# A change to a kernel

A Trainium2 kernel in raw Bass. Each change is traced through the code before it is run; then its result is given, and at the end why.

## The inputs

From the reference program:

~~~python
D_MODEL = 1024
BATCH = 1
SEQ = 512
DEPTH = 1
DEC_BATCH = 8
DEC_SEQ = 4
PAST_LEN = 2048
PAGE_SIZE = 128
CONV_W = D_MODEL // 2
CONV_K = 3
HEAD_DIM = 64
N_HEADS = (D_MODEL // 2) // HEAD_DIM
N_KV = 2
GROUP = N_HEADS // N_KV
ATT_W = N_HEADS * HEAD_DIM
KV_W = N_KV * HEAD_DIM
WINDOW = 128
Q_BLOCK = WINDOW
ATT_SCALE = HEAD_DIM ** -0.5
N_BRANCH = 2
IN_W = 3 * CONV_W + ATT_W + 2 * KV_W + N_BRANCH * D_MODEL
N_EXPERTS = 32
TOP_K = 4
D_FF = D_MODEL
SWIGLU_ALPHA = 1.702
SWIGLU_LIMIT = 7.0
MOE_BLOCK = 128
PLE_DIM = 256
RMS_EPS = 1e-5
kernel_name = "hybrid_gated_conv_swa_moe_step"
_drawn_inputs = setup_inputs
def setup_inputs(seed: int = 0) -> dict:
    key = jax.random.key(seed)
    ks = jax.random.split(key, 32)
    f32 = jnp.float32
    wb = min(WINDOW, PAST_LEN)
    nrm = lambda k, shape, s: jax.random.normal(k, shape, f32) * s
    gain = lambda k, shape: 1.0 + 0.01 * jax.random.normal(k, shape, f32)
    return {
        "x_prompt": nrm(ks[0], (BATCH, SEQ, D_MODEL), 1.0),
        "x_sample": nrm(ks[1], (DEC_BATCH, DEC_SEQ, D_MODEL), 1.0),
        "state_conv": nrm(ks[2], (DEPTH, DEC_BATCH, CONV_K - 1, CONV_W), 0.5),
        "cache_k": nrm(ks[3], (DEPTH, DEC_BATCH, wb, N_KV, HEAD_DIM), 1.0),
        "cache_v": nrm(ks[4], (DEPTH, DEC_BATCH, wb, N_KV, HEAD_DIM), 1.0),
        "p_prompt": nrm(ks[5], (DEPTH, BATCH, SEQ, PLE_DIM), 1.0),
        "p_sample": nrm(ks[6], (DEPTH, DEC_BATCH, DEC_SEQ, PLE_DIM), 1.0),
        "g_mix": gain(ks[7], (DEPTH, D_MODEL)),
        "w_in": nrm(ks[8], (DEPTH, D_MODEL, IN_W), D_MODEL ** -0.5),
        "conv_w": nrm(ks[9], (DEPTH, CONV_K, CONV_W), CONV_K ** -0.5),
        "sinks": nrm(ks[10], (DEPTH, N_HEADS), 0.5),
        "w_branch": nrm(ks[11], (DEPTH, N_BRANCH, CONV_W, D_MODEL), CONV_W ** -0.5),
        "w_out": nrm(ks[12], (DEPTH, D_MODEL, D_MODEL), D_MODEL ** -0.5),
        "g_ffn": gain(ks[13], (DEPTH, D_MODEL)),
        "w_router": nrm(ks[14], (DEPTH, D_MODEL, N_EXPERTS), D_MODEL ** -0.5),
        "b_router": nrm(ks[15], (DEPTH, N_EXPERTS), 0.01),
        "w_up": nrm(ks[16], (DEPTH, N_EXPERTS, D_MODEL, 2 * D_FF), D_MODEL ** -0.5),
        "b_up": nrm(ks[17], (DEPTH, N_EXPERTS, 2 * D_FF), 0.01),
        "w_down": nrm(ks[18], (DEPTH, N_EXPERTS, D_FF, D_MODEL), D_FF ** -0.5),
        "b_down": nrm(ks[19], (DEPTH, N_EXPERTS, D_MODEL), 0.01),
        "g_ple": gain(ks[20], (DEPTH, D_MODEL)),
        "w_ple_gate": nrm(ks[21], (DEPTH, D_MODEL, D_MODEL), D_MODEL ** -0.5),
        "w_ple": nrm(ks[22], (DEPTH, PLE_DIM, D_MODEL), PLE_DIM ** -0.5),
        "g_final": gain(ks[23], (D_MODEL,)),
    }
def setup_inputs(seed=0):
    import zlib
    import numpy as np
    out = dict(_drawn_inputs(seed))
    spreads = {}
    factors = {'b_up': 8.0, 'b_down': 8.0, 'g_ple': 200.0, 'g_final': 196.224}
    for name, (base, spread) in spreads.items():
        noise = np.random.default_rng([zlib.crc32(name.encode()), seed]).standard_normal(out[name].shape)
        drawn = base * np.exp(spread * noise) if base else spread * noise
        out[name] = __import__('jax').numpy.asarray(drawn.astype(out[name].dtype))
    for name, factor in factors.items():
        out[name] = (out[name] * factor).astype(out[name].dtype)
    return out
~~~

## The kernel

This version passes the check below. Parts that the changes do not touch are left out, as marked.

~~~python
# ... lines 1 to 3 stand in the diff
from concourse import mybir
F32 = mybir.dt.float32
F32R = mybir.dt.float32r
I32 = mybir.dt.int32
U32 = mybir.dt.uint32
ALU = mybir.AluOpType
ACT = mybir.ActivationFunctionType
AX_X = mybir.AxisListType.X
P = 128
D = 1024
KT = D // P
SEQ = 512
NSEQ, TDEC = 8, 4
TS = NSEQ * TDEC
T = SEQ + TS
NT = 5
ROWS = [P, P, P, P, TS]
HALF = T // 2
CW = 512
# ... lines 23 to 27 left out
NEXP, TOPK = 32, 4
FF = D
# ... lines 30 to 35 stand in the diff
RAW_MIX, RAW = 4, 6
SPL_MIX, SPL = 2, 3
Z_CHUNKS = 9
PAIRS = 4
BR_CHUNKS = 3 * PAIRS
# ... lines 41 to 43 left out
UPC, DNC = 8, 4
BLK = UPC + DNC
PEEL = 3
MAXOVER = 16
NB = NEXP + MAXOVER
ROWS_DUMP = T + P
# ... lines 50 to 52 left out
TB = tiles_after(Z_CHUNKS + BR_CHUNKS - 1) + NT
# ... lines 54 to 56 left out
def build(nc, A, O):
    with ExitStack() as ctx:
        def sem(name):
            return ctx.enter_context(nc.semaphore(name))
        SB0 = (nc.sbuf_base + 31) // 32 * 32
        nc.alloc_sbuf_tensor("slab", [P, 212800 // 4], F32)
        def at(name, shape, dt, off):
            n = int(np.prod(shape[1:])) * 4
            assert off + n <= 212800, (name, off + n)
            return nc.alloc_sbuf_tensor_at(name, shape, dt, offset=SB0 + off)
        CB = CH * 4
        raw = [at(f"raw{s}", [P, CH], F32, (s if s < 4 else s + 4) * CB) for s in range(RAW)]
        wh = [at(f"wh{s}", [P, CH], F32R, (4 + s if s < 2 else 10) * CB) for s in range(SPL)]
        wl = [at(f"wl{s}", [P, CH], F32R, (6 + s if s < 2 else 11) * CB) for s in range(SPL)]
        XA, XB = 8 * CB, 10 * CB
        R0 = 12 * CB
        R1 = R0 + 2 * KT * T * 4
        R2 = R1 + 2 * KT * T * 4
# ... lines 75 to 80 left out
        brow = at("brow", [NEXP, 3 * D], F32, R1 + NT * D * 4)
# ... lines 82 to 91 left out
        S = at("S", [P, NH, 256], F32, XA)
# ... lines 93 to 115 left out
        hrow = at("hrow", [P, NT, D], F32, R0)
# ... lines 117 to 126 left out
        ev = at("ev", [P, NT, TOPK], F32, off); off += (NT * 16 + 31) // 32 * 32
        esum = at("esum", [P, NT], F32, off); off += (32 + 31) // 32 * 32
        ersum = at("ersum", [P, NT], F32, off); off += (32 + 31) // 32 * 32
        oneh = at("oneh", [P, NT * TOPK, NEXP], F32, off); off += (NT * TOPK * NEXP * 4 + 31) // 32 * 32
# ... lines 131 to 133 left out
        slot = at("slot", [P, NT * TOPK], F32, off); off += (NT * TOPK * 4 + 31) // 32 * 32
        mask = at("mask", [P, NT, NEXP], F32, off); off += (NT * NEXP * 4 + 31) // 32 * 32
        before = at("before", [P, NT, NEXP], F32, off); off += (NT * NEXP * 4 + 31) // 32 * 32
        all4 = at("all4", [P, 4, NEXP], F32, off); off += (4 * NEXP * 4 + 31) // 32 * 32
        over = at("over", [P, 2], F32, off); off += (32 + 31) // 32 * 32
        pos = at("pos", [P, 1], F32, off); off += (32 + 31) // 32 * 32
        oh16 = at("oh16", [P, MAXOVER], F32, off); off += (64 + 31) // 32 * 32
# ... lines 141 to 151 stand in the diff
        yrow = at("yrow", [P, D], F32, R1 + 24576)
        Bsel = at("Bsel", [P, NT * TOPK, NB], F32, R2)
        iota = at("iota", [P, P], F32, R2 + 3840)
        rank1 = at("rank1", [P, NT * TOPK, P], F32, R2 + 17920)
# ... lines 156 to 163 stand in the diff
        prow = at("prow", [P, NT, PLE], F32, R2)
        pTh = at("pTh", [P, 2, T], F32R, R2 + 5120)
        pTl = at("pTl", [P, 2, T], F32R, R2 + 9472)
        xnb = at("xnb", [P, 3, D], F32, R2 + 5120)
        gfin = at("gfin", [P, D], F32, R2)
        gple = at("gple", [P, D], F32, R0 + 20480)
        gate_h = [wh[2], wh[0], at("gate_h2", [P, CH], F32R, 3 * CB), wh[1]]
        gate_l = [wl[2], wl[0], at("gate_l2", [P, CH], F32R, 8 * CB), wl[1]]
        off = RC
        def small(name, shape, dt=F32):
            nonlocal off
            t = at(name, shape, dt, off)
            off += (int(np.prod(shape[1:])) * 4 + 31) // 32 * 32
            return t
        ident = small("ident", [P, P])
# ... lines 179 to 197 left out
        gcol = small("gcol", [P, NB + 1])
        sst = small("sst", [P, 2, 8])
        stdt = small("stdt", [P, 2, 8])
        rinvt = small("rinvt", [P, 2, 8])
        iug = small("iug", [P, 1], U32)
        ius = small("ius", [P, 1], U32)
        tri = at("tri", [P, P], F32, RC + 512)
        ones = at("ones", [P, P], F32, RC + 1024)
        code = at("code", [P, 3], F32, RC + 2176)
# ... lines 207 to 214 stand in the diff
            return ps[:, 2 * s:2 * s + 2, :].rearrange("p b n -> p (b n)")
        m_dram = nc.dram_tensor("m_rows", (T, D), F32, kind="Internal").ap()
        h_dram = nc.dram_tensor("h_rows", (ROWS_DUMP, D), F32, kind="Internal").ap()
        bs_dram = nc.dram_tensor("bias_parts", (NEXP, 2, 3 * D), F32, kind="Internal").ap()
# ... lines 219 to 221 left out
        tiles_done = sem("tiles_done")
# ... lines 223 to 225 left out
        br_in = sem("br_in")
# ... lines 227 to 229 left out
        b_rnd = sem("b_rnd")
# ... lines 231 to 244 left out
        zero_done = sem("zero_done")
# ... lines 246 to 272 left out
        wo_ev = sem("wo_ev")
# ... lines 274 to 279 left out
        r_step = sem("r_step")
# ... lines 281 to 283 left out
        rows_out = sem("rows_out")
        zrow_done = sem("zrow_done")
        pool_set = sem("pool_set")
        ent_done = sem("ent_done")
        rank_hot = sem("rank_hot")
        row_mm = sem("row_mm")
# ... lines 290 to 303 stand in the diff
        al_done = sem("al_done")
        y_done = sem("y_done")
# ... lines 306 to 335 left out
        def _(sp):
            for i in range(NT):
                src = A["x_prompt"][0, P * i:P * i + P] if i < 4 else A["x_sample"].rearrange("n t d -> (n t) d")
# ... lines 339 to 362 left out
            for c in range(RAW_MIX, NM):
                sp.wait_ge(split_done, c - RAW_MIX + 1)
                sp.dma_start(raw[c % RAW_MIX][:], A["w_mix"][c]).then_inc(landed[c % RAW_MIX], 16)
# ... lines 366 to 378 left out
            sp.wait_ge(tiles_done, tiles_after(Z_CHUNKS + BR_CHUNKS - 2))
            sp.dma_start(hrow[:, 0:4, :], A["x_prompt"][0].rearrange("(i p) d -> p i d", p=P)).then_inc(xr_in, 16)
            sp.dma_start(hrow[0:TS, 4, :], A["x_sample"].rearrange("n t d -> (n t) d")).then_inc(xr_in, 16)
            sp.wait_ge(tiles_done, tiles_after(Z_CHUNKS + BR_CHUNKS - 1))
            sp.dma_start(gffn[:], A["g_ffn"].broadcast_to([P, D])).then_inc(r_in, 16)
            sp.dma_start(wr[:], A["w_router"][0].rearrange("(k p) e -> p k e", p=P)).then_inc(r_in, 16)
            sp.dma_start(brt[:], A["b_router"].broadcast_to([P, NEXP])).then_inc(r_in, 16)
            for t, n in ((tri, "c_tri"), (ones, "c_ones"), (code, "c_code"), (io16, "c_io16"), (io32, "c_io32"),
                         (codeb, "c_codeb")):
                sp.dma_start(t[:], A[n]).then_inc(rc_in, 16)
            w_up = A["w_up"][0].rearrange("e (k p) n -> e k p n", p=P)
            w_dn = A["w_down"][0].rearrange("e (c j p) n -> e c p j n", j=2, p=P)
            for m in (3, 4, 5, 2):
# ... lines 392 to 398 stand in the diff
                    for m in range(2):
# ... lines 400 to 411 stand in the diff
            sp.wait_ge(tab_done, 1)
            end = sp.value_load(tabN[0:1, 0:1], min_val=NEXP, max_val=NEXP + MAXOVER)
            nb = sp.value_load(tabN[0:1, 1:2], min_val=NEXP - PEEL, max_val=NEXP + MAXOVER - PEEL) + PEEL
            def body(i, first):
# ... lines 416 to 429 stand in the diff
                    else:
                        src = w_dn[bass.ds(e_prev, 1), l - UPC].rearrange("e p j n -> (e p) j n")
                    dst = raw[l % RAW][:] if l < UPC else raw[l % RAW][:].rearrange("p (j n) -> p j n", j=2)
                    sp.dma_start(dst, src).then_inc(landed[l % RAW], 16)
            body(1, True)
            body(2, False)
            with sp.Fori(PEEL, end) as i:
                body(i, False)
# ... lines 438 to 445 stand in the diff
                             w_dn[bass.ds(e_prev, 1), l].rearrange("e p j n -> (e p) j n")).then_inc(landed[l % RAW], 16)
            for g in range(PLE_CHUNKS):
                s = (4 + g) % RAW
                sp.wait_ge(split_done, NM + 12 * nb + g - RAW + 1)
                sp.dma_start(raw[s][:], A["w_ple_chunks"][g]).then_inc(landed[s], 16)
            sp.dma_start(gple[:], A["g_ple"].broadcast_to([P, D])).then_inc(gf_in, 16)
            sp.wait_ge(tr_done, NT + 2)
            sp.dma_start(gfin[:], A["g_final"].rearrange("(a d) -> a d", a=1).broadcast_to([P, D])).then_inc(gf_in, 16)
            sp.wait_ge(scattered, 16 * nb)
            for i in range(NT):
                src = h_dram[P * i:P * i + ROWS[i]]
                sp.dma_start(hrow[0:ROWS[i], i, :], src).then_inc(hb_in[i], 16)
            for i in range(NT):
                sp.wait_ge(o_done, i + 1)
                if i < 4:
                    sp.dma_start(O["y_prompt"][0, P * i:P * i + P], hrow[:, i, :]).then_inc(out_done, 16)
                else:
                    sp.dma_start(O["y_sample"].rearrange("n t d -> (n t) d"), hrow[0:TS, 4, :]).then_inc(out_done, 16)
# ... lines 464 to 466 left out
            sp.wait_ge(kv_cp, 32)
        @block.gpsimd
# ... lines 469 to 475 stand in the diff
                nc.gpsimd.indirect_dma_start(xg[:], None, m_dram, bass.IndirectOffsetOnAxis(ap=iug[:, 0:1], axis=0),
                                             bounds_check=T - 1, oob_is_err=False).then_inc(gathered, 16)
            def scatter(i):
                pool.wait_ge(y_done, i + 1)
                nc.gpsimd.tensor_copy(ius[:], rowi[:, bass.ds(i, 1)]).then_inc(pool_set, 1)
# ... lines 481 to 487 stand in the diff
            end = pool.value_load(tabN[0:1, 0:1], min_val=NEXP, max_val=NEXP + MAXOVER)
            nb = pool.value_load(tabN[0:1, 1:2], min_val=NEXP - PEEL, max_val=NEXP + MAXOVER - PEEL) + PEEL
# ... lines 490 to 495 stand in the diff
                gather(i + 1)
                pool.wait_ge(scattered, 16 * i - 32)
# ... lines 498 to 503 left out
        def _(act):
            def round_chunk(s, slot, land):
                act.wait_ge(landed[s], land)
                nc.scalar.activation(wh[slot][:], raw[s][:], ACT.Copy).then_inc(rounded, 1)
            def round_mix(c):
                if c >= SPL_MIX:
                    act.wait_ge(tiles_done, tiles_after(c - SPL_MIX))
                round_chunk(c % RAW_MIX, c % SPL_MIX, 16 * mix_uses(c))
            def round_wo(g):
                c = Z_CHUNKS + BR_CHUNKS + g
                if g == 0:
                    act.wait_ge(tiles_done, tiles_after(c - SPL_MIX))
                elif g == 1:
                    act.wait_ge(conv_out, 32)
                elif g == 2:
                    act.wait_ge(tiles_done, tiles_after(c - SPL_MIX - 1))
# ... lines 520 to 522 left out
                nc.scalar.activation(wo_h[g][:], raw[c % RAW_MIX][:], ACT.Copy).then_inc(rounded, 1)
# ... lines 524 to 533 left out
            def x_high(i):
                act.wait_ge(tr_done, i + 1)
                r = ROWS[i]
                nc.scalar.activation(aTh[:, :, P * i:P * i + r],
                                     slot2(i % 3)[:, 0:KT * r].rearrange("p (k n) -> p k n", k=KT), ACT.Copy)\
# ... lines 539 to 542 left out
                x_stat(i)
                x_high(i - 1)
# ... lines 545 to 554 stand in the diff
                if n < 2:
                    ins = nc.scalar.activation(kvT[:, n, :].rearrange("p (b n) -> p b n", b=2), src, ACT.Copy)
                elif n < 6:
                    nc.scalar.activation(qTh[:, n - 2, 0:HALF], src[:, 0, :], ACT.Copy)
                    nc.scalar.activation(qTh[:, n - 2, HALF:], src[:, 1, 0:SEQ - HALF], ACT.Copy)
                    ins = nc.scalar.activation(qS[:, n - 2, :], src[:, 1, SEQ - HALF:HALF], ACT.Copy)
# ... lines 561 to 574 left out
            def probs(n):
                act.wait_ge(at_tr, n + 1)
                lo = 1 if n == 0 else 0
                nc.scalar.activation(PT[:, 0:8, :].rearrange("p (h k) q -> p h k q", k=2)[:, :, lo:, :],
                                     ps[:, 4:6, :].rearrange("p b (h k q) -> p (b h) k q", k=2, q=P)[:, :, lo:, :],
                                     ACT.Copy).then_inc(at_ea, 1)
            def mixed(n):
                act.wait_ge(at_pv, n + 1)
                nc.scalar.activation(yTh[:, CT:2 * CT, P * n:P * n + P],
                                     ps[:, 4, :].rearrange("p (j q) -> p j q", j=CT), ACT.Copy).then_inc(at_yh, 1)
# ... lines 585 to 639 left out
            for dp in range(PAIRS):
                c = Z_CHUNKS + 3 * dp
                for r in range(2):
                    for u in range(2):
# ... lines 644 to 649 left out
                        src = slot2(2 * r + u).rearrange("p (b n) -> p b n", b=2)[:, :, 0:HALF]
# ... lines 651 to 668 left out
            def moe_stat(i):
                r = ROWS[i]
                act.wait_ge(wo_ev, i + 1)
# ... lines 672 to 676 left out
            def m_copy(i):
# ... lines 678 to 680 left out
                nc.scalar.activation(mTf[:, i % 2, 0:KT * ROWS[i]], slot2(2)[:, 0:KT * ROWS[i]], ACT.Copy).then_inc(mtr_ev, 1)
# ... lines 682 to 687 left out
            nc.scalar.activation(ev[:], ev[:], ACT.Exp).then_inc(r_exp, 1)
            def round_pro(m):
                if m == 0:
                    act.wait_ge(tiles_done, TB)
                elif m >= 3:
                    act.wait_ge(tiles_done, TB + m - 2)
                round_chunk(pro_slot(m), (m + 1) % SPL, 16 * pro_use(m))
            def round_body(i, l):
                act.wait_ge(tiles_done, TB + 12 * i - 4 + l - SPL + 1)
                round_chunk(l % RAW, l % SPL, 32 * i + 16 * (used_body[l % RAW] + l // RAW - 1))
            def xh_copy(b, up_done):
                act.wait_ge(tx_done, b + 1)
# ... lines 700 to 709 stand in the diff
            def y_copy(b, chunk_done):
                act.wait_ge(tiles_done, chunk_done)
                nc.scalar.activation(yrow[:], slot2(2), ACT.Copy, scale=gcol[:, bass.ds(b, 1)]).then_inc(y_done, 1)
# ... lines 713 to 732 stand in the diff
                        y_copy(i - 2, TB + 12 * i - 4)
                    if l == 6:
# ... lines 735 to 748 stand in the diff
            for k in range(2):
                act.wait_ge(tr_done, NT + k + 1)
                nc.scalar.activation(pTh[:, k, :], slot2(k)[:, 0:T], ACT.Copy).then_inc(th_done, 1)
            ah_copy(nb - 1)
            for l in range(1, DNC):
                round_body(nb, l)
            def round_ple(g, dst):
# ... lines 756 to 758 left out
                nc.scalar.activation(dst[:], raw[slot][:], ACT.Copy).then_inc(rounded, 1)
            act.wait_ge(tiles_done, TB + 12 * nb - 2)
            round_ple(0, wh[1])
            act.wait_ge(tiles_done, TB + 12 * nb - 1)
# ... lines 763 to 768 left out
            def pp_copy(i):
                act.wait_ge(pp_mm, i + 1)
                nc.scalar.activation(pp[0:ROWS[i], i, :], slot2(PP_SLOT[i])[0:ROWS[i], :], ACT.Copy).then_inc(pp_ev, 1)
# ... lines 772 to 810 left out
        def _(dve):
# ... lines 812 to 892 left out
            def z_mult(n):
                dve.wait_ge(tiles_done, n + 1)
                src = slot2(n % 2).rearrange("p (b n) -> p b n", b=2)[:, :, 0:HALF]
# ... lines 896 to 932 left out
            def query_low(n):
                dve.wait_ge(zev_act, n + 1)
                src = slot2(n % 2).rearrange("p (b n) -> p b n", b=2)
# ... lines 936 to 1017 left out
            for dp in range(PAIRS):
# ... lines 1019 to 1025 left out
                for u in range(2):
# ... lines 1027 to 1029 left out
                    for r in range(2):
                        src = slot2(2 * u + r).rearrange("p (b n) -> p b n", b=2)[:, :, 0:HALF]
# ... lines 1032 to 1108 left out
            nc.vector.tensor_tensor(rank1[:, :, 0:NEXP].rearrange("p (i k) e -> p i k e", k=TOPK),
                                    oneh[:].rearrange("p (i k) e -> p i k e", k=TOPK), before_me, ALU.mult).then_inc(r_step, 1)
            dve.wait_ge(r_step, b + 5)
            nc.vector.tensor_reduce(rk0[:], rank1[:, :, 0:NEXP], AX_X, ALU.add).then_inc(r_step, 1)
# ... lines 1113 to 1115 left out
            nc.vector.tensor_scalar(oh16[:], io16[:], pos[:, 0:1], over[:, 0:1], ALU.is_equal, ALU.mult).then_inc(r_step, 1)
            nc.vector.tensor_scalar(lap[:], rk0[:], float(P), None, ALU.is_ge).then_inc(r_step, 1)
            for j in range(2, 5):
                dve.wait_ge(r_step, b + 7 + j)
                nc.vector.scalar_tensor_tensor(out=lap[:], in0=rk0[:], scalar=float(P * j), in1=lap[:], op0=ALU.is_ge,
                                               op1=ALU.add).then_inc(r_step, 1)
            dve.wait_ge(r_step, b + 12)
            nc.vector.scalar_tensor_tensor(out=key[:], in0=lap[:], scalar=float(NEXP), in1=topf[:].rearrange("p i k -> p (i k)"),
                                           op0=ALU.mult, op1=ALU.add).then_inc(r_step, 1)
# ... lines 1125 to 1128 left out
            nc.vector.tensor_scalar(blk[:, NEXP:NB], ps[:, 3, P:P + MAXOVER], -1.0, None, ALU.add).then_inc(r_step, 1)
# ... lines 1130 to 1134 left out
            nc.vector.tensor_tensor(entry[:, :, 0, :], Bsel[:], tok1[:].unsqueeze(2).broadcast_to(pairs), ALU.mult)
            gates = ev[:].rearrange("p i k -> p (i k)").unsqueeze(2).broadcast_to(pairs)
            nc.vector.tensor_tensor(entry[:, :, 1, :], Bsel[:], gates, ALU.mult).then_inc(ent_done, 1)
            dve.wait_ge(io_in, 16)
            for i in range(NT):
# ... lines 1140 to 1147 stand in the diff
            nc.vector.scalar_tensor_tensor(out=padi[:], in0=ps[:, 6, 0:NB], scalar=-1.0, in1=padi[:], op0=ALU.add, op1=ALU.add)\
              .then_inc(row_step, 1)
            dve.wait_ge(row_step, 3)
            nc.vector.tensor_copy(rowi[:, 0:NB], padi[:]).then_inc(row_step, 2)
# ... lines 1152 to 1154 left out
            nc.vector.tensor_scalar(tabN[:, 1:2], ps[0:1, 3, 64:65], float(NEXP - PEEL), None, ALU.add).then_inc(tab_done, 1)
# ... lines 1156 to 1158 left out
                split(NM + 12 * i - 4 + l + 1, l % RAW, l % SPL)
            def rows_low(b):
# ... lines 1161 to 1223 stand in the diff
                  .then_inc(tl_done, 1)
            act_low(nb - 1)
            for l in range(1, DNC):
                split_body(nb, l)
            def split_ple(g, hi, lo):
                dve.wait_ge(rounded, NM + 12 * nb + g + 1)
                nc.vector.tensor_tensor(lo[:], raw[(4 + g) % RAW][:], hi[:].bitcast(F32), ALU.subtract).then_inc(split_done, 1)
# ... lines 1231 to 1239 left out
            def n_rows(i):
# ... lines 1241 to 1244 left out
                nc.vector.scalar_tensor_tensor(out=xnb[0:r, i % 3, :], in0=hrow[0:r, i, :], scalar=scalar, in1=gple[0:r, :],
                                               op0=ALU.mult, op1=ALU.mult).then_inc(nrow, 1)
            def n_low(i):
                dve.wait_ge(nhi, i + 1)
                tok = slice(P * i, P * i + ROWS[i])
                nc.vector.tensor_tensor(nTl[:, :, tok], slot2(2)[:, 0:KT * ROWS[i]].rearrange("p (k n) -> p k n", k=KT),
                                        nTh[:, :, tok].bitcast(F32), ALU.subtract).then_inc(nlo, 1)
# ... lines 1252 to 1274 left out
        def _(pe):
            mmul = nc.tensor.matmul
# ... lines 1277 to 1519 left out
            mmul(out, ones[:], before[:].rearrange("p i e -> p (i e)"), start=False, stop=True).then_inc(rk_mm, 1)
            pe.wait_ge(r_step, R0S + ROUT * NT + 4)
            mmul(ps[:, 2, 0:1], tri[:], over[:, 0:1], start=True, stop=True).then_inc(rk_mm, 1)
# ... lines 1523 to 1527 left out
            def ta(i):
                pe.wait_ge(act_rows, 2 * i + 2)
                for k in range(KT):
                    ins = nc.tensor.transpose(slot2(3)[:, P * k:P * k + P], arow[:, P * k:P * k + P], ident[:])
                ins.then_inc(ta_done, 1)
# ... lines 1533 to 1553 stand in the diff
            mmul(ps[0:1, 3, 64:65], ones[:, 0:1], over[:, 0:1], start=True, stop=True)
            mmul(ps[:, 3, P:P + MAXOVER], codeb[:], oh16[:], start=True, stop=True).then_inc(rk_mm, 1)
            pe.wait_ge(ent_done, 1)
            for i in range(NT):
                r = ROWS[i]
                pe.wait_ge(rank_hot, i + 1)
                for k in range(TOPK):
                    n = TOPK * i + k
# ... lines 1562 to 1567 stand in the diff
            pe.wait_ge(b_rnd, 2)
# ... lines 1569 to 1585 stand in the diff
                        ta(i - 1)
                    if l == 7:
                        pe.wait_ge(al_done, i)
# ... lines 1589 to 1598 stand in the diff
            end = pe.value_load(tabN[0:1, 0:1], min_val=NEXP, max_val=NEXP + MAXOVER)
# ... lines 1600 to 1613 stand in the diff
                down_chunk(l, l % SPL)
            pe.wait_ge(split_done, NM + 12 * nb + 1)
            pe.wait_ge(tl_done, NT + 2)
            w_h = wh[1][:].rearrange("p (k n) -> p k n", k=2)
# ... lines 1618 to 1628 left out
            def n_turn(i):
# ... lines 1630 to 1632 left out
                else:
                    pe.wait_ge(y_done, nb)
# ... lines 1635 to 1666 left out
def kernel(**inputs):
# ... lines 1668 to 1677 left out
    cols = [k0 + rng] + [q0 + head[:256], q0 + head[256:]] + [b + rng for b in (CW, CW + 256, 2 * CW, 2 * CW + 256, 0, 256)]
# ... lines 1679 to 1693 left out
    A = {n: nc.dram_tensor(n, v.shape, mybir.dt.from_np(v.dtype), kind="ExternalInput").ap() for n, v in arrays.items()}
# ... lines 1695 to 1724 left out
~~~

## The check

Each version is built for the chip and then run in the instruction-level simulator with its race detector on. The run must end, and the outputs must be finite and agree with the reference within bounds. A version can fail by a data race, a semaphore race, a deadlock, NaN or inf, wrong values, a read of memory that it has not written, or a refusal by the build. The simulator fills memory that was never written with NaN and refuses most reads of bytes that still belong to an earlier tile.

## Change 1, to the kernel above

~~~diff
--- before.py
+++ after.py
@@ -1,3 +1,4 @@
+import math
 from contextlib import ExitStack
 import numpy as np
 import concourse.bass as bass
@@ -30,6 +31,7 @@
 PLE = 256
 EPS = 1e-5
 ALPHA, LIMIT = 1.702, 7.0
+SILU_MAX = ALPHA * LIMIT / (1.0 + math.exp(-ALPHA * LIMIT))
 SLOPE = [2.0 ** (-8.0 * (h + 1) / NH) for h in range(NH)]
 CH = 2048
 PP_SLOT = [0, 1, 3, 0, 1]
@@ -141,11 +143,10 @@
         tabE = at("tabE", [1, 64], I32, off); off += (256 + 31) // 32 * 32
         tabN = at("tabN", [1, 8], I32, off); off += (32 + 31) // 32 * 32
         assert off <= R1
-        xTh = at("xTh", [P, KT, P], F32R, R0)
-        xTl = at("xTl", [P, KT, P], F32R, R0 + 4096)
-        xg = at("xg", [P, D], F32, R0 + 8192)
+        xTh = at("xTh", [P, KT, P], F32R, R2 + 17920)
+        xTl = at("xTl", [P, KT, P], F32R, R2 + 22016)
+        xg = at("xg", [P, D], F32, R2 + 26112)
         gl = at("gl", [P, 2, FF], F32, R1)
-        sgm = at("sgm", [P, FF], F32, R1 + 8192)
         arow = at("arow", [P, FF], F32, R1 + 12288)
         acTh = at("acTh", [P, KT, P], F32R, R1 + 16384)
         acTl = at("acTl", [P, KT, P], F32R, R1 + 20480)
@@ -156,8 +157,12 @@
         entry = at("entry", [P, NT * TOPK, 2, NB], F32, R2 + 28160)
         blk = at("blk", [P, NB], F32, R2 + 35840)
         padi = at("padi", [P, NB], F32, R2 + 36032)
-        bup = at("bup", [2, 2 * FF], F32R, R2 + 5120)
-        bdn = at("bdn", [2, D], F32R, R2 + 13824)
+        bup = at("bup", [P, 512], F32R, R2 + 5120)
+        gpr = at("gpr", [P, NT * TOPK, NEXP], F32, R2 + 7168)
+        gsum = at("gsum", [P, NT, NEXP], F32, R2 + 9728)
+        gs3 = at("gs3", [P, NT, 3 * NEXP], F32R, R2 + 10368)
+        bd3 = at("bd3", [3 * NEXP, D], F32R, R2 + 13824)
+        gT3 = at("gT3", [3 * NEXP, T], F32R, R2 + 36224)
         nTh = at("nTh", [P, KT, T], F32R, R1)
         nTl = at("nTl", [P, KT, T], F32R, R1 + KT * T * 4)
         pp = at("pp", [P, NT, D], F32, R2 + 17920)
@@ -207,8 +212,8 @@
         io16 = at("io16", [P, MAXOVER], F32, RC + 2208)
         io32 = at("io32", [P, NEXP], F32, RC + 2272)
         codeb = at("codeb", [P, P], F32, RC + 1536)
-        one2 = small("one2", [2, P], F32R)
-        one2f = small("one2f", [2, P])
+        one4 = small("one4", [P, P], F32R)
+        one4f = small("one4f", [P, P])
         assert off <= 212800, off
         ps = nc.alloc_psum_tensor("ps", [P, 8, 512], F32)
         def slot2(s):
@@ -290,14 +295,22 @@
         row_step = sem("row_step")
         io_in = sem("io_in")
         bup_in = sem("bup_in")
-        bdn_in = sem("bdn_in")
+        bd_in = sem("bd_in")
+        b_one = sem("b_one")
+        gsum_done = sem("gsum_done")
+        gs_hi = sem("gs_hi")
+        gs_lo = sem("gs_lo")
+        gs_tr = sem("gs_tr")
+        gs_ev = sem("gs_ev")
+        bd_mm = sem("bd_mm")
+        h_done = sem("h_done")
+        h_out = sem("h_out")
         gathered = sem("gathered")
         tx_done = sem("tx_done")
         xh_done = sem("xh_done")
         xl_done = sem("xl_done")
-        gl_done = sem("gl_done")
-        sig_done = sem("sig_done")
-        u_done = sem("u_done")
+        lin_done = sem("lin_done")
+        silu_done = sem("silu_done")
         act_rows = sem("act_rows")
         ta_done = sem("ta_done")
         ah_done = sem("ah_done")
@@ -392,7 +405,7 @@
                 s = pro_slot(m)
                 sp.wait_ge(split_done, {0: 24, 1: 21, 2: 22, 3: 23}[s] + 1)
                 sp.dma_start(raw[s][:], w_up[0, m]).then_inc(landed[s], 16)
-            sp.dma_start(h_dram[T:ROWS_DUMP], A["c_zero"]).then_inc(rows_out, 16)
+            sp.dma_start(h_dram[T:ROWS_DUMP], A["c_zero"]).then_inc(h_out, 16)
             for i in range(NT):
                 if i == NT - 1:
                     sp.wait_ge(tiles_done, TB)
@@ -400,12 +413,13 @@
                         sp.dma_start(raw[pro_slot(m)][:], w_up[0, m]).then_inc(landed[pro_slot(m)], 16)
                     sp.dma_start(iota[:], A["c_iota"]).then_inc(io_in, 16)
                 rows = slice(P * i, P * i + ROWS[i])
-                sp.wait_ge(wo_ev, i + 1)
-                sp.dma_start(h_dram[rows], hrow[0:ROWS[i], i, :]).then_inc(rows_out, 16)
                 sp.wait_ge(m_done, i + 1)
                 sp.dma_start(m_dram[rows], mrow[0:ROWS[i], i, :]).then_inc(rows_out, 16)
             sp.wait_ge(b_out, 32)
-            sp.dma_start(bup[:].bitcast(F32), bs_dram[0, :, 0:2 * FF]).then_inc(bup_in, 16)
+            for g in range(3):
+                sp.dma_start(bd3[NEXP * g:NEXP * g + NEXP].bitcast(F32), bs_dram[:, g % 2, 2 * FF:]).then_inc(bd_in, 16)
+            for g in range(4):
+                sp.dma_start(bup[32 * g:32 * g + 2].bitcast(F32), bs_dram[0, :, 512 * g:512 * g + 512]).then_inc(bup_in, 16)
             for m in (6, 7):
                 sp.wait_ge(split_done, NM + m - RAW + 1)
                 sp.dma_start(raw[pro_slot(m)][:], w_up[0, m]).then_inc(landed[pro_slot(m)], 16)
@@ -416,14 +430,15 @@
                 e_cur = sp.value_load(tabE[0:1, bass.ds(i, 1)], min_val=0, max_val=NEXP - 1)
                 e_prev = sp.value_load(tabE[0:1, bass.ds(i - 1, 1)], min_val=0, max_val=NEXP - 1)
                 sp.wait_ge(tiles_done, TB + 1 if first else TB + 12 * i - 15)
-                sp.dma_start(bup[:].bitcast(F32), bs_dram[bass.ds(e_cur, 1), :, 0:2 * FF].rearrange("e j n -> (e j) n"))\
-                  .then_inc(bup_in, 16)
+                for g in range(4):
+                    sp.dma_start(bup[32 * g:32 * g + 2].bitcast(F32),
+                                 bs_dram[bass.ds(e_cur, 1), :, 512 * g:512 * g + 512].rearrange("e j n -> (e j) n"))\
+                      .then_inc(bup_in, 16)
                 for l in range(BLK):
-                    if l == UPC:
-                        if not first:
-                            sp.wait_ge(tiles_done, TB + 12 * i - 7)
-                        sp.dma_start(bdn[:].bitcast(F32), bs_dram[bass.ds(e_prev, 1), :, 2 * FF:].rearrange("e j n -> (e j) n"))\
-                          .then_inc(bdn_in, 16)
+                    if first and l == 5:
+                        for t in range(NT):
+                            sp.wait_ge(h_done, t + 1)
+                            sp.dma_start(h_dram[P * t:P * t + ROWS[t]], hrow[0:ROWS[t], t, :]).then_inc(h_out, 16)
                     sp.wait_ge(split_done, NM + 12 * i - 4 + l - RAW + 1)
                     if l < UPC:
                         src = w_up[bass.ds(e_cur, 1), l].rearrange("e p n -> (e p) n")
@@ -438,8 +453,6 @@
             e_prev = sp.value_load(tabE[0:1, bass.ds(nb - 1, 1)], min_val=0, max_val=NEXP - 1)
             sp.dma_start(prow[:, 0:4, :], A["p_prompt"][0, 0].rearrange("(i p) d -> p i d", p=P)).then_inc(p_in, 16)
             sp.dma_start(prow[0:TS, 4, :], A["p_sample"][0].rearrange("n t d -> (n t) d")).then_inc(p_in, 16)
-            sp.wait_ge(tiles_done, TB + 12 * nb - 7)
-            sp.dma_start(bdn[:].bitcast(F32), bs_dram[bass.ds(e_prev, 1), :, 2 * FF:].rearrange("e j n -> (e j) n")).then_inc(bdn_in, 16)
             for l in range(DNC):
                 sp.wait_ge(split_done, NM + 12 * nb - 4 + l - RAW + 1)
                 sp.dma_start(raw[l % RAW][:].rearrange("p (j n) -> p j n", j=2),
@@ -469,7 +482,10 @@
         def _(pool):
             nc.gpsimd.memset(upP[:, :, 0:2], 0.0).then_inc(zero_done, 1)
             nc.gpsimd.memset(qbd[:], 0.0).then_inc(zero_done, 1)
-            nc.gpsimd.memset(one2f[:], 1.0).then_inc(zero_done, 1)
+            nc.gpsimd.memset(one4f[:], 1.0).then_inc(zero_done, 1)
+            pool.wait_ge(br_in, 32)
+            lin_bias = brow[:, 0:2 * FF].rearrange("e (n t) -> e n t", t=2)[:, :, 1]
+            nc.gpsimd.tensor_scalar(lin_bias, lin_bias, 1.0, None, ALU.add).then_inc(b_one, 1)
             def gather(b):
                 nc.gpsimd.tensor_copy(iug[:], rowi[:, bass.ds(b, 1)]).then_inc(pool_set, 1)
                 pool.drain()
@@ -481,7 +497,7 @@
                 pool.drain()
                 nc.gpsimd.indirect_dma_start(h_dram, bass.IndirectOffsetOnAxis(ap=ius[:, 0:1], axis=0), yrow[:], None,
                                              bounds_check=ROWS_DUMP - 1, compute_op=ALU.add).then_inc(scattered, 16)
-            pool.wait_ge(rows_out, 16 * (1 + 2 * NT))
+            pool.wait_ge(rows_out, 16 * NT)
             pool.wait_ge(row_step, 5)
             gather(0)
             pool.wait_ge(tab_done, 1)
@@ -490,6 +506,7 @@
             for b in range(1, PEEL + 1):
                 pool.wait_ge(tx_done, b)
                 gather(b)
+            pool.wait_ge(h_out, 16 * (1 + NT))
             scatter(0)
             with pool.Fori(PEEL, end) as i:
                 pool.wait_ge(tx_done, i + 1)
@@ -545,10 +562,10 @@
             round_mix(0)
             x_high(NT - 1)
             round_mix(1)
-            act.wait_ge(br_in, 32)
+            act.wait_ge(b_one, 1)
             nc.scalar.activation(bhi[:], brow[:], ACT.Copy).then_inc(b_rnd, 1)
             act.wait_ge(zero_done, 3)
-            nc.scalar.activation(one2[:], one2f[:], ACT.Copy).then_inc(b_rnd, 1)
+            nc.scalar.activation(one4[:], one4f[:], ACT.Copy).then_inc(b_rnd, 1)
             def z_copy(n):
                 act.wait_ge(tiles_done, n + 1)
                 src = slot2(n % 2).rearrange("p (b n) -> p b n", b=2)[:, :, 0:HALF]
@@ -700,10 +717,12 @@
                 if up_done is not None:
                     act.wait_ge(tiles_done, up_done)
                 nc.scalar.activation(xTh[:].rearrange("p k n -> p (k n)"), slot2(3), ACT.Copy).then_inc(xh_done, 1)
-            def sigm(i, hf):
-                act.wait_ge(gl_done, 2 * i + hf + 1)
-                nc.scalar.activation(sgm[:, 512 * hf:512 * hf + 512], gl[:, 0, 512 * hf:512 * hf + 512], ACT.Sigmoid,
-                                     scale=ALPHA).then_inc(sig_done, 1)
+            def silu(i, up_done):
+                act.wait_ge(tiles_done, up_done)
+                act.wait_ge(act_rows, 2 * i)
+                for hf in range(2):
+                    src = ps[:, 2 * hf:2 * hf + 2, :].rearrange("p b (n t) -> p (b n) t", t=2)[:, :, 0]
+                    nc.scalar.activation(gl[:, 0, 512 * hf:512 * hf + 512], src, ACT.Silu, scale=ALPHA).then_inc(silu_done, 1)
             def ah_copy(i):
                 act.wait_ge(ta_done, i + 1)
                 nc.scalar.activation(acTh[:].rearrange("p k n -> p (k n)"), slot2(3), ACT.Copy).then_inc(ah_done, 1)
@@ -713,20 +732,23 @@
             round_pro(0)
             round_pro(1)
             round_pro(2)
+            act.wait_ge(gsum_done, 1)
+            nc.scalar.activation(gs3[:, :, 0:NEXP], gsum[:], ACT.Copy)
+            nc.scalar.activation(gs3[:, :, NEXP:2 * NEXP], gsum[:], ACT.Copy).then_inc(gs_hi, 1)
+            act.wait_ge(gs_tr, 1)
+            nc.scalar.activation(gT3[:], slot2(2)[0:3 * NEXP, 0:T], ACT.Copy).then_inc(gs_ev, 1)
             xh_copy(0, None)
             for m in range(3, 8):
                 round_pro(m)
             round_body(1, 0)
             round_body(1, 1)
             xh_copy(1, TB + 8)
+            silu(0, TB + 8)
             round_body(1, 2)
-            sigm(0, 0)
             def body(i, first):
                 for l in range(BLK):
                     if not (first and l < 3):
                         round_body(i, l)
-                    if l == (2 if first else 0):
-                        sigm(i - 1, 1)
                     if l == 2 and not first:
                         if not (isinstance(i, int) and i == 2):
                             act.wait_ge(scattered, 16 * i - 32)
@@ -735,14 +757,13 @@
                         ah_copy(i - 1)
                     if l == 10:
                         xh_copy(i + 1, TB + 12 * i + 4)
-                sigm(i, 0)
+                        silu(i, TB + 12 * i + 4)
             body(1, True)
             body(2, False)
             end = act.value_load(tabN[0:1, 0:1], min_val=NEXP, max_val=NEXP + MAXOVER)
             nb = act.value_load(tabN[0:1, 1:2], min_val=NEXP - PEEL, max_val=NEXP + MAXOVER - PEEL) + PEEL
             with act.Fori(PEEL, end) as i:
                 body(i, False)
-            sigm(nb - 1, 1)
             round_body(nb, 0)
             act.wait_ge(scattered, 16 * nb - 32)
             y_copy(nb - 2, TB + 12 * nb - 4)
@@ -1140,8 +1161,14 @@
                 mine = slice(TOPK * i, TOPK * i + TOPK)
                 nc.vector.tensor_tensor(rank1[:, mine, :], iota[:].unsqueeze(1).broadcast_to([P, TOPK, P]),
                                         slot[:, mine].unsqueeze(2).broadcast_to([P, TOPK, P]), ALU.is_equal).then_inc(rank_hot, 1)
+            nc.vector.tensor_tensor(gpr[:], oneh[:], ev[:].rearrange("p i k -> p (i k)").unsqueeze(2).broadcast_to([P, NT * TOPK, NEXP]),
+                                    ALU.mult).then_inc(r_step, 1)
+            dve.wait_ge(r_step, b + 18)
+            nc.vector.tensor_reduce(gsum[:], gpr[:].rearrange("p (i k) e -> p i e k", k=TOPK), AX_X, ALU.add).then_inc(gsum_done, 1)
+            dve.wait_ge(gs_hi, 1)
+            nc.vector.tensor_tensor(gs3[:, :, 2 * NEXP:], gsum[:], gs3[:, :, 0:NEXP].bitcast(F32), ALU.subtract).then_inc(gs_lo, 1)
             dve.wait_ge(row_mm, 1)
-            nc.vector.tensor_copy(gcol[:, 0:NB], ps[:, 6, NB:2 * NB]).then_inc(row_step, 1)
+            nc.vector.tensor_scalar(gcol[:, 0:NB], ps[:, 6, NB:2 * NB], 1.0 / ALPHA, None, ALU.mult).then_inc(row_step, 1)
             nc.vector.scalar_tensor_tensor(out=padi[:], in0=ps[:, 6, 0:NB], scalar=0.0, in1=padr[:].broadcast_to([P, NB]),
                                            op0=ALU.is_equal, op1=ALU.mult).then_inc(row_step, 1)
             dve.wait_ge(row_step, 2)
@@ -1161,63 +1188,62 @@
                 dve.wait_ge(xh_done, b + 1)
                 nc.vector.tensor_tensor(xTl[:].rearrange("p k n -> p (k n)"), slot2(3),
                                         xTh[:].bitcast(F32).rearrange("p k n -> p (k n)"), ALU.subtract).then_inc(xl_done, 1)
-            def clamp(i, hf, up_done):
+            def linear(i, up_done):
                 dve.wait_ge(tiles_done, up_done)
-                if hf == 0:
-                    dve.wait_ge(act_rows, 2 * i)
-                src = ps[:, 2 * hf:2 * hf + 2, :].rearrange("p b (n t) -> p (b n) t", t=2)
-                nc.vector.tensor_scalar(gl[:, 0, 512 * hf:512 * hf + 512], src[:, :, 0], LIMIT, None, ALU.min)
-                nc.vector.tensor_scalar(gl[:, 1, 512 * hf:512 * hf + 512], src[:, :, 1], LIMIT, -LIMIT, ALU.min, ALU.max)\
-                  .then_inc(gl_done, 1)
-            def swiglu(i, hf):
-                dve.wait_ge(gl_done, 2 * i + hf + 1)
-                a = arow[:, 512 * hf:512 * hf + 512]
-                nc.vector.scalar_tensor_tensor(out=a, in0=gl[:, 1, 512 * hf:512 * hf + 512], scalar=1.0,
-                                               in1=gl[:, 0, 512 * hf:512 * hf + 512], op0=ALU.add, op1=ALU.mult)\
-                  .then_inc(u_done, 1)
-                dve.wait_ge(u_done, 2 * i + hf + 1)
-                dve.wait_ge(sig_done, 2 * i + hf + 1)
-                nc.vector.tensor_tensor(a, a, sgm[:, 512 * hf:512 * hf + 512], ALU.mult).then_inc(act_rows, 1)
+                for hf in range(2):
+                    src = ps[:, 2 * hf:2 * hf + 2, :].rearrange("p b (n t) -> p (b n) t", t=2)[:, :, 1]
+                    nc.vector.tensor_scalar(gl[:, 1, 512 * hf:512 * hf + 512], src, LIMIT + 1.0, 1.0 - LIMIT, ALU.min, ALU.max)\
+                      .then_inc(lin_done, 1)
+            def swiglu(i):
+                for hf in range(2):
+                    dve.wait_ge(lin_done, 2 * i + hf + 1)
+                    dve.wait_ge(silu_done, 2 * i + hf + 1)
+                    cols = slice(512 * hf, 512 * hf + 512)
+                    nc.vector.scalar_tensor_tensor(out=arow[:, cols], in0=gl[:, 0, cols], scalar=SILU_MAX, in1=gl[:, 1, cols],
+                                                   op0=ALU.min, op1=ALU.mult).then_inc(act_rows, 1)
             def act_low(i):
                 dve.wait_ge(ah_done, i + 1)
                 nc.vector.tensor_tensor(acTl[:].rearrange("p k n -> p (k n)"), slot2(3),
                                         acTh[:].bitcast(F32).rearrange("p k n -> p (k n)"), ALU.subtract).then_inc(al_done, 1)
+            def add_bias(t):
+                r = ROWS[t]
+                dve.wait_ge(bd_mm, t + 1)
+                nc.vector.tensor_tensor(hrow[0:r, t, :], slot2(2)[0:r, :], hrow[0:r, t, :], ALU.add).then_inc(h_done, 1)
             TB8 = TB + UPC
+            dve.wait_ge(pool_set, 1)
             split_pro(0)
+            add_bias(0)
             split_pro(1)
+            rows_low(0)
             split_pro(2)
-            rows_low(0)
             for m in range(3, 8):
+                if m < 3 + NT - 1:
+                    add_bias(m - 2)
                 split_pro(m)
             split_body(1, 0)
             split_body(1, 1)
-            clamp(0, 0, TB8)
-            clamp(0, 1, TB8)
             rows_low(1)
+            linear(0, TB8)
             split_body(1, 2)
             def body(i, first):
                 for l in range(BLK):
                     if not (first and l < 3):
                         split_body(i, l)
-                    if l == (2 if first else 0):
-                        swiglu(i - 1, 0)
                     if l == (3 if first else 1):
-                        swiglu(i - 1, 1)
+                        swiglu(i - 1)
                     if l == 6:
                         act_low(i - 1)
                     if l == 10:
                         rows_low(i + 1)
-                        clamp(i, 0, TB + 12 * i + 4)
-                clamp(i, 1, TB + 12 * i + 4)
+                        linear(i, TB + 12 * i + 4)
             body(1, True)
             body(2, False)
             end = dve.value_load(tabN[0:1, 0:1], min_val=NEXP, max_val=NEXP + MAXOVER)
             nb = dve.value_load(tabN[0:1, 1:2], min_val=NEXP - PEEL, max_val=NEXP + MAXOVER - PEEL) + PEEL
             with dve.Fori(PEEL, end) as i:
                 body(i, False)
-            swiglu(nb - 1, 0)
-            swiglu(nb - 1, 1)
             split_body(nb, 0)
+            swiglu(nb - 1)
             for k in range(2):
                 dve.wait_ge(th_done, NT + k + 1)
                 nc.vector.tensor_tensor(pTl[:, k, :], slot2(k)[:, 0:T], pTh[:, k, :].bitcast(F32), ALU.subtract)\
@@ -1533,21 +1559,19 @@
             def up_chunk(k, slot):
                 if k == 0:
                     for n in range(4):
-                        mmul(ps[:, n, :], one2[:], bup[:, 512 * n:512 * n + 512], start=True, stop=False)
+                        mmul(ps[:, n, :], one4[32 * n:32 * n + 2, :], bup[32 * n:32 * n + 2, :], start=True, stop=False)
                 for x, w in ((xTh, wh), (xTh, wl), (xTl, wh)):
                     for n in range(4):
                         ins = mmul(ps[:, n, :], x[:, k, :], w[slot][:, 512 * n:512 * n + 512], start=False,
                                    stop=(k == UPC - 1 and x is xTl))
                 ins.then_inc(tiles_done, 1)
             def down_chunk(c, slot):
-                if c == 0:
-                    for n in range(2):
-                        mmul(ps[:, 4 + n, :], one2[:], bdn[:, 512 * n:512 * n + 512], start=True, stop=False)
                 for j in range(2):
                     for a, w in ((acTh, wh), (acTh, wl), (acTl, wh)):
                         for n in range(2):
                             ins = mmul(ps[:, 4 + n, :], a[:, 2 * c + j, :], w[slot][:, D * j + 512 * n:D * j + 512 * n + 512],
-                                       start=False, stop=(c == DNC - 1 and j == 1 and a is acTl))
+                                       start=(c == 0 and j == 0 and a is acTh and w is wh),
+                                       stop=(c == DNC - 1 and j == 1 and a is acTl))
                 ins.then_inc(tiles_done, 1)
             pe.wait_ge(r_step, R0S + ROUT * NT + 8)
             mmul(ps[0:1, 3, 0:MAXOVER], code[:, 0:1], oh16[:], start=True, stop=True)
@@ -1562,6 +1586,19 @@
                     ins = mmul(ps[:, 6, 0:2 * NB], rank1[0:r, n, :], entry[0:r, n].rearrange("p c b -> p (c b)"),
                                start=(n == 0), stop=(n == NT * TOPK - 1))
             ins.then_inc(row_mm, 1)
+            pe.wait_ge(gs_lo, 1)
+            for i in range(NT):
+                r = ROWS[i]
+                ins = nc.tensor.transpose(slot2(2)[0:3 * NEXP, P * i:P * i + r], gs3[0:r, i, :].bitcast(F32), ident[0:r, 0:r])
+            ins.then_inc(gs_tr, 1)
+            def bias_rows(t):
+                pe.wait_ge(h_done, t) if t else pe.wait_ge(gs_ev, 1)
+                r = ROWS[t]
+                for n in range(2):
+                    ins = mmul(ps[0:r, 4 + n, :], gT3[:, P * t:P * t + r], bd3[:, 512 * n:512 * n + 512], start=True, stop=True)
+                ins.then_inc(bd_mm, 1)
+            pe.wait_ge(bd_in, 48)
+            bias_rows(0)
             pe.wait_ge(row_step, 5)
             tx(0)
             pe.wait_ge(tab_done, 1)
@@ -1569,17 +1606,20 @@
             for k in range(UPC):
                 pe.wait_ge(split_done, NM + k + 1)
                 if k == 0:
-                    pe.wait_ge(bup_in, 16)
+                    pe.wait_ge(bup_in, 64)
                     pe.wait_ge(xl_done, 1)
                 up_chunk(k, (k + 1) % SPL)
+                if 1 <= k < NT:
+                    bias_rows(k)
                 if k == 7:
                     tx(1)
             def body(i, first):
                 for l in range(UPC):
                     pe.wait_ge(split_done, NM + 12 * i - 4 + l + 1)
                     if l == 0:
-                        pe.wait_ge(bup_in, 16 * i + 16)
-                        pe.wait_ge(gl_done, 2 * i)
+                        pe.wait_ge(bup_in, 64 * i + 64)
+                        pe.wait_ge(lin_done, 2 * i)
+                        pe.wait_ge(silu_done, 2 * i)
                         pe.wait_ge(xl_done, i + 1)
                     up_chunk(l, l % SPL)
                     if l == 3:
@@ -1589,10 +1629,8 @@
                         tx(i + 1)
                 for l in range(UPC, BLK):
                     pe.wait_ge(split_done, NM + 12 * i - 4 + l + 1)
-                    if l == UPC:
-                        pe.wait_ge(bdn_in, 16 * i)
-                        if not first:
-                            pe.wait_ge(y_done, i - 1)
+                    if l == UPC and not first:
+                        pe.wait_ge(y_done, i - 1)
                     down_chunk(l - UPC, l % SPL)
             body(1, True)
             body(2, False)
@@ -1600,14 +1638,14 @@
             nb = pe.value_load(tabN[0:1, 1:2], min_val=NEXP - PEEL, max_val=NEXP + MAXOVER - PEEL) + PEEL
             with pe.Fori(PEEL, end) as i:
                 body(i, False)
-            pe.wait_ge(gl_done, 2 * nb)
+            pe.wait_ge(lin_done, 2 * nb)
+            pe.wait_ge(silu_done, 2 * nb)
             pe.wait_ge(p_in, 32)
             for k in range(2):
                 transpose_tiles(prow, k, k, T).then_inc(tr_done, 1)
             pe.wait_ge(xl_done, nb + 1)
             ta(nb - 1)
             pe.wait_ge(al_done, nb)
-            pe.wait_ge(bdn_in, 16 * nb)
             pe.wait_ge(y_done, nb - 1)
             for l in range(DNC):
                 pe.wait_ge(split_done, NM + 12 * nb - 4 + l + 1)
~~~

### Trace

1. The diff in order.
 - Constant `SILU_MAX` is added.
 - `xTh`, `xTl`, `xg` move from R0 to R2+17920, R2+22016 and R2+26112; `sgm` goes.
 - `bup` becomes [P,512]; `bdn` goes; `gpr`, `gsum`, `gs3`, `bd3`, `gT3` appear in R2. `one2` becomes `one4`.
 - New semaphores cover bias, Silu and h rows.
 - SP: h rows are stored from body 1; `bd3` and four `bup` pieces are loaded.
 - Pool: +1 on linear biases; its waits are split between `rows_out` and `h_out`.
 - ACT: Silu read from PSUM banks 0-3; `gs3` and `gT3` copies.
 - DVE: gate sums, `gcol` scaled by 1/ALPHA, `linear`, shorter `swiglu`, `add_bias`.
 - PE: row-tiled bias matmuls, no bias in `down_chunk`, `gs3` transposes, `bias_rows`.

2. Arithmetic. The old value is min(g,7)·sigmoid(1.702·min(g,7))·(clamp(l)+1). Silu with `scale=ALPHA` gives 1.702·g·sigmoid(1.702·g). Above g=7 it exceeds `SILU_MAX` and below it stays under, so `ALU.min` reproduces the clamp. The surplus 1.702 is removed in `gcol`. The bias carries the +1, and the bounds 8 and -6 are `LIMIT + 1.0` and `1.0 - LIMIT`. The values agree.

3. Does the down bias keep its gate? It leaves the blocks, so it must equal the sum of gate·bias per token. `gs3` holds high, high, low gates; `bd3` with `g % 2` holds high, low, high parts. The K=96 product gives hh+hl+lh, added once to `hrow`. Its gates come from `ev`, as in `entry`, without 1/ALPHA. Correct.

4. R2 bytes. `bup` 5120-7168, `gpr` 7168-9728, `gsum` to 10368, `gs3` to 12288, `bd3` 13824-17920, `gT3` 36224-38400, where `pp` already ends (17920+20480). `one4` costs the same 512 bytes per partition as `one2`. Nothing grows past the old end.

5. `xTh`, `xTl`, `xg` span 17920-30208, over `rank1` (to 28160) and the start of `entry`. Gather(0) waits `row_step, 5`, set by DVE after `row_mm`, which follows PE's last read of both. `xTh` and `xTl` follow through `tx_done` and `xh_done`. At the tail, PE waits `xl_done, nb + 1` before the work that leads to `pp_mm` and the `pp` write. Closed. Earlier tenants of `bd3`'s bytes stand in left-out lines.

6. Gate-sum chain. `gpr` must bring `r_step` to b+18; visible counts give `key` b+13, and lines 1125-1128 and 1130-1134 are left out, so this count cannot be formed. After it, `gsum_done` frees ACT, `gs_hi` frees DVE's low part (and covers DVE's own `gsum` write), `gs_lo` frees PE, `gs_tr` frees ACT's copy, and `gs_ev` frees `bias_rows(0)`. ACT's first `gs3` copy has no increment, but ACT is strict FIFO and the second carries it.

7. Do the prologue engines cycle? ACT first runs `round_pro(0..2)`, needing `TB`, which precedes. DVE then runs `split_pro(0)`, `add_bias(0)`, `split_pro(1)`, `rows_low(0)`, `split_pro(2)`. `add_bias(0)` needs `bd_mm` 1, which needs `bd_in` 48; SP issues those loads before its wait on NM+1. PE's chunk 0 needs `xl_done` 1, reached without chunk 0. At m=3 `add_bias(1)` needs `bias_rows(1)`, after chunk 1, whose split is done. At m=6 `add_bias(4)` needs chunk 4, split at m=4. Each step needs only earlier ones.

8. Banks 4 and 5. `bias_rows(t)` waits `h_done, t`, so DVE has read tile t-1. Body 1's first `down_chunk` has no `y_done` wait, but waits `split_done` NM+17, incremented by DVE long after `add_bias(4)`. The removed bias matmul's `start=True` moves to c=0, j=0, `acTh`, `wh`, once per bank. Closed.

9. h rows. SP's body 1 at l=5 waits `h_done` 1..5; before that, l=4 waits NM+7, reached after `add_bias(4)`. `h_out` totals 16·6=96, matching Pool's `16 * (1 + NT)` before scatter(0). `rows_out` totals 80, matching `16 * NT`. Gathers 1-3 before the `h_out` wait need only `tx_done` 1-3, which no scatter blocks. The final `hrow` reload waits `scattered`, hence after the stores.

10. `bup`: four DMAs give 64 per block; PE waits 64, then `64 * i + 64`. SP reloads after TB+1, or TB+9 for i=2, which is block 1's first up chunk, after its bias matmuls. Row tiles 0, 32, 64, 96 write banks 0, 1, 2, 3, all different, so the Trainium skill's (TensorE tiling, PSUM) warning on different row tiles sharing a bank is not met among them. Each full-height matmul follows in queue order.

11. Dropped `act_rows` wait in `linear`: may `gl[:, 1]` be overwritten under `swiglu(i-1)`? Between them `act_low(i-1)` waits `ah_done`, which descends from PE's `act_rows` wait, so both reads are complete. `silu` keeps its own `act_rows, 2 * i` for `gl[:, 0]`. PE's next up phase waits both `lin_done` and `silu_done` at 2i.

12. Silu and `linear` both read banks 0-3 after the same `tiles_done`. Can ACT and DVE read one bank together? The Trainium skill (PSUM) counts even read against read as a collision on one bank and quadrant. No semaphore orders this pair directly. After `xh_copy` ACT goes straight to Silu, whereas DVE must still run `rows_low`, 1024 columns out of banks 6 and 7, started only at `xh_done`. Two 512-column Silus take about as long or less: ScalarE (172+512)/1.2 is about 570 ns each, 1140 in all, against DVE (120+1024)/0.96, about 1190 ns. The first halves are well apart, and the last pair uses banks 2,3 one `linear` half later still. No write is involved, so the bytes themselves do not race. This remains an exposure, not a certain failure.

13. Tail. ACT rounds chunk 0 of nb without needing `swiglu(nb-1)`; DVE then splits and runs it, and PE's `ta(nb-1)` waits `act_rows` 2nb. PE's prior waits on `lin_done` and `silu_done` 2nb are met at l=10 of the last body. No cycle.

14. Biases. Pool waits `br_in, 32`, adds 1 in SBUF, raises `b_one`; ACT rounds only after it. `brow` is SBUF, legal for Pool.

15. No certain fault follows. The riskiest access is Silu's read of banks 0-3 beside `linear`; overwriting is closed by PE's two waits, and overlap is kept off by `rows_low` ahead of `linear`. The unseen `r_step` count is second. A pass is expected.

Verdict before the run: it passes the check (chance of passing: 71 in 100).

### Result

The version failed with a data race.

~~~text
PsumBankConflict: PSUM bank conflict (core 0): DVE READ(ps) and the earlier Activation READ(ps) both use PSUM bank 0, partitions 0-31, and nothing orders them: the earlier instruction is Activation instruction #186 and engine DVE is only synchronized with Activation instructions through #185.
Prior Instruction I-1348 : ACT Activation wait:S[act_rows]>=0 out=[dt.float32@gl_127_set:[[2048, 128], [1, 512]]] in=[dt.float32@ps_set:[[4096, 128], [2, 512]], 0, 1.702, 0] func=ActivationFunctionType.Silu  update:S[silu_done]++1
Current Instruction I-2335 : DVE TensorScalarPtr wait:S[tiles_done]>=55 out=[dt.float32@gl_127_set+1024:[[2048, 128], [1, 512]]] in=[dt.float32@ps_set+1:[[4096, 128], [2, 512]], 8, -6] op0=AluOpType.min reverse0=False op1=AluOpType.max reverse1=False apply_transpose=False is_tensor_scalar_addr=False is_scalar_tensor_tensor=False is_tensor_tensor_scan=False negate_second_output=False  update:S[lin_done]++1
~~~

## Trying a fix

Step 12 of the trace found it: Activation instruction #186 is `silu(0)`'s first half and I-2335 is `linear(0)`'s. Both read bank 0 after `tiles_done` 55, and DVE knows Activation only through #185. An order per half is needed; the time spent in `rows_low` supplies none.

~~~diff
--- before.py
+++ after.py
@@ -1192,4 +1192,5 @@
                 dve.wait_ge(tiles_done, up_done)
                 for hf in range(2):
+                    dve.wait_ge(silu_done, 2 * i + hf + 1)
                     src = ps[:, 2 * hf:2 * hf + 2, :].rearrange("p b (n t) -> p (b n) t", t=2)[:, :, 1]
                     nc.vector.tensor_scalar(gl[:, 1, 512 * hf:512 * hf + 512], src, LIMIT + 1.0, 1.0 - LIMIT, ALU.min, ALU.max)\
~~~

Each half of `linear` now follows the Silu that read its two banks, in every block. No cycle appears: `silu(i)` needs the up tiles and `act_rows` 2i, which `swiglu(i-1)` raised earlier on DVE, and `xh_copy(i+1)` needs only PE. No count or space changes. The remaining risk is a later fault that this stop hid, in the bias stores, the loops or the tail. Chance of passing: 84 in 100.

The patched version passed the check.

The passing run shows that no unordered bank access was left for the race detector to report, and that the check finds no further fault in the tail and the loops; the patched version was not run on a chip. The try's "`xh_copy(i+1)` needs only PE" holds for its own waits alone: PE raises `tx_done` in `tx`, whose lines are left out, so that there is no cycle through it rests on the passing run. The patch cures the fault. It gives up the overlap of `linear` with the Silu of the same half, while half 0 may still run beside Silu's half 1 on other banks. The waits on `silu_done` in `swiglu` are now redundant but harmless.

## Why change 1 failed

The PSUM page of the Trainium skill decides the case: two engines must be ordered on one bank and quadrant, reads included. Before the change, only DVE's `clamp` read the up projection from these banks; `sigm` read `gl` in SBUF after `gl_done`.

A chip is exposed too: the page reports `PSUM_COLLISION` and mostly wrong data when such reads overlap. Whether these overlap in time was not run.

The trace in hindsight. Step 12 went wrong. It named the exact pair, the rule and the fact that "No semaphore orders this pair directly", then leaned on estimated durations, and step 15 closed on them: "overlap is kept off by `rows_low` ahead of `linear`". A semaphore or queue order was needed; a margin of 1190 ns against 1140 ns is neither. The estimate also assumed that ACT starts Silu at once. The ScalarE page charges about 2.66 µs for a table-set switch, and `ACT.Exp` ran earlier, so ACT may start later; where the load is placed is not printed.

"No write is involved, so the bytes themselves do not race" is beside the point, since step 12 itself cites that the page counts read against read. The printed lines were enough: `silu_done` was awaited on DVE only in `swiglu`, after `linear`.

Step 15 called this the riskiest access and still forecast a pass. The overwrite closures in step 11 hold. The `r_step` count left open in step 6 caused no failure: the patched version keeps those lines and passes.

To carry over. When a change gives a second engine its own read of a PSUM bank and quadrant that another engine reads, look for an order between the two readers, by one semaphore or a chain of waits, not only from the writer to each. An estimate of durations does not order them.
